# A change to a kernel

A Trainium2 kernel in raw Bass. Each change is traced through the code before it is run; then its result is given, and at the end why.

## The inputs

From the reference program:

~~~python
D_MODEL = 1024
BATCH = 1
SEQ = 1024
DEPTH = 1
DEC_BATCH = 8
DEC_SEQ = 16
PAST_LEN = 256
CHUNK = 64
D_RNN = D_MODEL
RNN_HEADS = 16
RNN_HEAD_DIM = D_RNN // RNN_HEADS
CONV_WIDTH = 4
RG_C = 8.0
D_SGU = D_MODEL
SGU_HEADS = 8
SGU_HEAD_DIM = D_SGU // SGU_HEADS
SGU_CHUNK = 128
D_FF = 2816
D_IN = 2 * D_RNN + 2 * D_SGU + 2 * D_MODEL
N_MOD = 9
EPS = 1e-6
kernel_name = 'hybrid_rglru_sgu_stream_step'
_drawn_inputs = setup_inputs
def setup_inputs(seed: int = 0) -> dict:
    key = jax.random.key(seed)
    ks = iter(jax.random.split(key, 48))
    def nrm(shape, scale):
        return jax.random.normal(next(ks), shape, jnp.float32) * scale
    L, D = DEPTH, D_MODEL
    inp = {}
    inp['x_prompt'] = nrm((BATCH, SEQ, D), 1.0)
    inp['x_sample'] = nrm((DEC_BATCH, DEC_SEQ, D), 1.0)
    inp['cache_conv'] = nrm((L, DEC_BATCH, CONV_WIDTH - 1, D_RNN), 1.0)
    inp['state_rglru'] = nrm((L, DEC_BATCH, D_RNN), 0.5)
    inp['c_prompt'] = nrm((BATCH, D), 1.0)
    inp['c_sample'] = nrm((DEC_BATCH, D), 1.0)
    inp['w_ada_final'] = nrm((D, 2 * D), 0.5 * D ** -0.5)
    inp['b_ada_final'] = nrm((2 * D,), 0.01)
    inp['g_final'] = 1.0 + nrm((D,), 0.02)
    inp['w_ada'] = nrm((L, D, N_MOD * D), 0.5 * D ** -0.5)
    inp['b_ada'] = nrm((L, N_MOD * D), 0.01)
    inp['g_ffn1'] = 1.0 + nrm((L, D), 0.02)
    inp['w_ffn1_gate'] = nrm((L, D, D_FF), D ** -0.5)
    inp['w_ffn1_up'] = nrm((L, D, D_FF), D ** -0.5)
    inp['w_ffn1_down'] = nrm((L, D_FF, D), D_FF ** -0.5)
    inp['g_mix'] = 1.0 + nrm((L, D), 0.02)
    inp['w_in'] = nrm((L, D, D_IN), D ** -0.5)
    inp['w_conv'] = nrm((L, CONV_WIDTH, D_RNN), CONV_WIDTH ** -0.5)
    inp['b_conv'] = nrm((L, D_RNN), 0.01)
    inp['w_rg_a'] = nrm((L, RNN_HEADS, RNN_HEAD_DIM, RNN_HEAD_DIM), RNN_HEAD_DIM ** -0.5)
    inp['b_rg_a'] = nrm((L, D_RNN), 0.01)
    inp['w_rg_x'] = nrm((L, RNN_HEADS, RNN_HEAD_DIM, RNN_HEAD_DIM), RNN_HEAD_DIM ** -0.5)
    inp['b_rg_x'] = nrm((L, D_RNN), 0.01)
    a_c = jax.random.uniform(next(ks), (L, D_RNN), jnp.float32, minval=0.9, maxval=0.999)
    s = a_c ** (1.0 / RG_C)
    inp['rg_lambda'] = jnp.log(s) - jnp.log1p(-s)
    inp['ln_v_g'] = 1.0 + nrm((L, D_SGU), 0.02)
    inp['ln_v_b'] = nrm((L, D_SGU), 0.01)
    inp['w_spatial'] = nrm((L, SGU_HEADS, SGU_CHUNK, SGU_CHUNK), SGU_CHUNK ** -0.5)
    inp['b_spatial'] = 1.0 + nrm((L, SGU_HEADS, SGU_CHUNK), 0.02)
    inp['w_out'] = nrm((L, D, D), D ** -0.5)
    inp['g_ffn2'] = 1.0 + nrm((L, D), 0.02)
    inp['w_ffn2_gate'] = nrm((L, D, D_FF), D ** -0.5)
    inp['w_ffn2_up'] = nrm((L, D, D_FF), D ** -0.5)
    inp['w_ffn2_down'] = nrm((L, D_FF, D), D_FF ** -0.5)
    return inp
def setup_inputs(seed=0):
    import zlib
    import numpy as np
    out = dict(_drawn_inputs(seed))
    spreads = {}
    factors = {'b_ada_final': 4.344,
     'g_final': 27.879,
     'g_ffn1': 8.0,
     'b_rg_a': 31.585,
     'b_rg_x': 8.0,
     'ln_v_g': 23.375,
     'ln_v_b': 45.931,
     'b_spatial': 198.806,
     'g_ffn2': 23.647}
    for name, (base, spread) in spreads.items():
        noise = np.random.default_rng([zlib.crc32(name.encode()), seed]).standard_normal(out[name].shape)
        drawn = base * np.exp(spread * noise) if base else spread * noise
        out[name] = __import__('jax').numpy.asarray(drawn.astype(out[name].dtype))
    for name, factor in factors.items():
        out[name] = (out[name] * factor).astype(out[name].dtype)
    return out
~~~

## The kernel

This version passes the check below. Parts that the changes do not touch are left out, as marked.

~~~python
import itertools
import numpy as np
import concourse.bass as bass
from concourse import mybir
F32 = mybir.dt.float32
F32R = mybir.dt.float32r
ALU = mybir.AluOpType
ACT = mybir.ActivationFunctionType
ds = bass.ds
P = 128
D = 1024
KT = D // P
KH = KT // 2
SEQ = 1024
NS, LS = 8, 16
NSEQ = 1 + NS
TOK = SEQ + NS * LS
# ... lines 18 to 20 left out
PH = SEQ // 2
NT = TOK // P
# ... lines 23 to 38 left out
GROUP = 32
SIDES = P // GROUP
# ... lines 41 to 45 left out
SHIFT1, SCALE1, GATE1, SHIFTM, SCALEM, GATEM, SHIFT2, SCALE2, GATE2, SHIFTF, SCALEF = range(11)
# ... lines 47 to 50 left out
A11, A21 = (0, 2), (1, 3)
S1, S2, A12, A22, S3, S4 = (4, 5), (6, 7), (8, 9), (10, 11), (12, 13), (14, 15)
O_B11, O_T1, O_T2, O_B21, O_T3, O_T4, O_B22 = range(7)
# ... lines 54 to 90 left out
FACTORS_MADE = {name: n for n, name in enumerate(
# ... lines 92 to 118 left out
def build(nc, ins, outs):
    cursor = [1152]
    def at(name, shape, dtype=F32, offset=None):
        size = 4 * int(np.prod(shape[1:]))
        if offset is None:
            offset = cursor[0]
            cursor[0] += -(-size // 32) * 32
        assert offset + size <= nc.sbuf_usable_end, name
        return nc.alloc_sbuf_tensor_at(name, shape, dtype, offset=offset, align_bytes=32)
    ident = at("ident", [P, P])
    ones = at("ones", [P, 8])
    ada = at("ada", [P, NADA, NSEQ])
    vecT = at("vecT", [P, NVEC])
    badaT = at("badaT", [P, NADA])
# ... lines 133 to 138 stand in the diff
    vstd = at("vstd", [P, NT + 1])
    bnst = at("bnst", [P, NT, 2, 6])
    fold = at("fold", [P, NSEQ])
# ... lines 142 to 144 left out
    base = cursor[0]
    SLOT = 4 * 2 * KH * PH
    ring_at = base + 7 * SLOT + 8192
    raw_at = ring_at + 32768
    s1_at = raw_at + 16384
    keep_at = s1_at + 4096
    spare_at = keep_at + 4096
# ... lines 152 to 157 stand in the diff
    wraw = at("wraw", [P, 2, 2, KH, 2 * P], offset=raw_at)
    s1 = at("s1", [P, 2, KH, P], offset=s1_at)
    x = at("x", [P, KT, TOK], offset=x_at)
    def over_x(name, k, half, dtype=F32):
        return at(name, [P, PH], dtype, offset=x_at + 4 * (TOK * k + half * PH))
    g11 = at("g11", [P, PH], offset=keep_at)
    h11 = at("h11", [P, PH], offset=keep_at + 2048)
# ... lines 165 to 169 left out
    ada_in = [over_x(f"ada_in{i}", *place) for i, place in enumerate(((3, 0), (7, 0), (6, 1), (7, 1)))]
# ... lines 171 to 199 left out
    acc = [n_acc[i % 2] for i in range(4)]
# ... lines 201 to 215 left out
    w_ada_sb = at("w_ada_sb", [P, 2 * FIRST, KT, HALF], offset=base)
    xrow = at("xrow", [P, NT, D], offset=base + 4 * SLOT)
    small_at = base + 4 * SLOT + 4 * NT * D
    vrow = at("vrow", [NVEC, P], offset=small_at)
    brow = at("brow", [NADA, P], offset=small_at + 512)
# ... lines 221 to 227 stand in the diff
    w_lo = at("w_lo", [P, RING, UNIT], F32R, offset=ring_at + 24576)
    raw = at("raw", [P, 2, UNIT], offset=ring_at + 49152)
    v_all = at("v_all", [P, NT, D], offset=base)
    row = 4 * TOK
    gg, ug, ww, ii, qn, rt, v_in = (at(name, [P, TOK], offset=base + row * i) for i, name in
                                    enumerate(("gg", "ug", "ww", "ii", "qn", "rt", "v_in")))
    sig = at("sig", [P, NCH, CH], offset=base + 7 * row)
    b_at = base + 7 * SLOT - 4096
# ... lines 236 to 241 left out
    xr = at("xr", [P, HIST + SEQ + NS * (HIST + LS) + 1], offset=spare_at + 16384)
# ... lines 243 to 258 left out
    rg_dram = nc.dram_tensor("rg_dram", [KT, P, 2 * P], F32).ap()
    h_dram = nc.dram_tensor("h_dram", [ROUNDS * 7 * P, 2, PH], F32).ap()
    hs_dram = nc.dram_tensor("hs_dram", [ROUNDS * P, 2, 2, P], F32).ap()
    def sem(name):
        return nc.alloc_semaphore(name)
# ... lines 264 to 272 left out
    x_spilled = sem("x_spilled")
    x_spilled_late = sem("x_spilled_late")
# ... lines 275 to 281 stand in the diff
    vn_stored = [sem(f"vn_stored{b}") for b in range(3)]
    v_loaded = sem("v_loaded")
# ... lines 284 to 288 left out
    x_turned = sem("x_turned")
    ada_mm = sem("ada_mm")
    ada_folded = sem("ada_folded")
    sumsq_mm = sem("sumsq_mm")
# ... lines 293 to 330 left out
    samples_act = sem("samples_act")
    w_lo_ready = sem("w_lo_ready")
    u_lo_ready = sem("u_lo_ready")
    u_sum = sem("u_sum")
    op_scaled = sem("op_scaled")
    op_sum = sem("op_sum")
# ... lines 337 to 350 left out
    mod_step = sem("mod_step")
    x_in = sem("x_in")
# ... lines 353 to 377 left out
    yrow_dve = sem("yrow_dve")
    tail_ready = sem("tail_ready")
# ... lines 380 to 386 stand in the diff
    ws_masked = sem("ws_masked")
    def samples(ap):
# ... lines 389 to 391 left out
    def per_sample(v, k):
        return ada[:, v * KT + k, 1:NSEQ].unsqueeze(2).broadcast_to([P, NS, LS])
    def per_sample_of(v, k, count):
        return ada[:, v * KT + k:v * KT + k + count, 1:NSEQ].unsqueeze(3).broadcast_to([P, count, NS, LS])
    def scaled_blocks(f, half, c):
        return NSQ * f + 4 * SCALED[f].index((half, c))
    def prompt_scalar(v, k):
        return ada[:, v * KT + k, 0:1]
# ... lines 400 to 404 left out
    def split_lo(dve, n, par, slot_):
        dve.wait_ge(w_hi_ready, n + 1)
        nc.vector.tensor_tensor(w_lo[:, slot_, :], raw[:, par, :], w_hi[:, slot_, :].bitcast(F32),
                                ALU.subtract).then_inc(w_lo_ready, 1)
# ... lines 409 to 430 left out
    def summed(f, g, i):
        return g * 8 + (f * ALL * 8 + i)
# ... lines 433 to 436 left out
    def no_round_before(f, g):
        return f == 0 and isinstance(g, int) and g == 0
# ... lines 439 to 459 left out
                return {"A11": raw_tile(m, 0, 0, n), "A21": raw_tile(m, 0, 1, n), "S1": s1[:, m, 0:n, :],
                        "S2": raw_tile(m, 0, 0, n), "A12": raw_tile(m, 1, 0, n), "A22": raw_tile(m, 1, 1, n),
                        "S3": raw_tile(m, 0, 1, n), "S4": raw_tile(m, 1, 0, n)}[name]
    def unit_hi(act, f, g, u):
# ... lines 464 to 469 left out
        else:
            which = {S1: (1, 2), S3: (3, 5), S2: (4, 6), S4: (7, 8)}
            act.wait_ge(u_sum, summed(f, g, next(c[m] for pair, c in which.items() if u in pair)))
# ... lines 473 to 479 left out
    def unit_lo(dve, f, g, u):
        n = depth(g)
# ... lines 482 to 488 stand in the diff
            m = i - 1
            dve.wait_ge(wraw_loaded[2 * m], loaded)
            dve.wait_ge(wraw_loaded[2 * m + 1], loaded)
            out, a, b, op = s1[:, m, 0:n, :], raw_tile(m, 0, 1, n), raw_tile(m, 1, 1, n), ALU.add
        elif i in (3, 5):
            m = (i - 3) // 2
            dve.wait_ge(u_lo_ready, made(f, g, A21[m]))
            dve.wait_ge(u_sum, summed(f, g, 1 + m))
            out, a, b, op = raw_tile(m, 0, 1, n), raw_tile(m, 0, 0, n), raw_tile(m, 0, 1, n), ALU.subtract
        elif i in (4, 6):
            m = (i - 4) // 2
            dve.wait_ge(u_lo_ready, made(f, g, A11[m]))
            dve.wait_ge(u_sum, summed(f, g, i - 1))
            out, a, b, op = raw_tile(m, 0, 0, n), s1[:, m, 0:n, :], raw_tile(m, 0, 0, n), ALU.subtract
# ... lines 503 to 511 stand in the diff
        kk = k if o in (O_B11, O_T1, O_T2, O_T3) else k + KH
        c = 1 if o in (O_T3, O_B22) else 0
        return x[:, kk, c * PH:(c + 1) * PH]
    def tile_rows(sp, t):
        rows = ins["x_prompt"].rearrange("b (n s) d -> s (b n) d", s=P)
        prompt = min(3 * t + 3, NT - 1)
        sp.dma_start(xrow[:, 3 * t:prompt, :], rows[:, 3 * t:prompt, :]).then_inc(x_loaded[t], 16)
        if prompt < 3 * t + 3:
            sp.dma_start(xrow[:, NT - 1, :], ins["x_sample"].rearrange("b s d -> (b s) d")).then_inc(x_loaded[t], 16)
    def xr_samples(t):
        return t[:, HIST + SEQ:HIST + SEQ + NS * (HIST + LS)].rearrange("p (b l) -> p b l", b=NS)
    block = nc.Block()
    with block:
        @block.sync
        def _(sp):
# ... lines 527 to 533 left out
            sp.dma_start(crow[0:1, :], ins["c_prompt"]).then_inc(c_loaded, 16)
            sp.dma_start(crow[1:NSEQ, :], ins["c_sample"]).then_inc(c_loaded, 16)
# ... lines 536 to 576 left out
                sp.dma_start(slot[name][:, 0:n, :, :].bitcast(F32), src).then_inc(slot_loaded[name], 16)
            def load_samples(group):
                q0, n = GROUPS[group]
# ... lines 580 to 585 stand in the diff
                    next_weights(f, g, 1, 0)
                    next_weights(f, g, 0, 1)
                    next_weights(f, g, 1, 1)
# ... lines 589 to 592 left out
                def stores_after(f_, g):
                    for i in range(3, 7):
                        store_stage(f_, g, i)
# ... lines 596 to 601 stand in the diff
                next_weights(f, g, 0, 1)
                next_weights(f, g, 1, 1)
                def after(event, rho=-1):
# ... lines 605 to 698 left out
            def spill(rows, stored, cols=slice(0, TOK)):
                sp.dma_start(x_dram[:, rows, cols], x[:, rows, cols]).then_inc(stored, 16)
# ... lines 701 to 705 left out
            sp.wait_ge(x_in, 8)
            spill(slice(0, KH), x_spilled, slice(0, PH))
            tile_rows(sp, 2)
            ada_half(2)
# ... lines 710 to 727 stand in the diff
                sp.dma_start(x_dram[:, rows, cols], x2[:, rows, cols]).then_inc(stored, 16)
            w_in = ins["w_in"].rearrange("o k n -> (o k) n")
            w_v = w_in.rearrange("(k p) n -> p k n", p=P)
            sp.wait_ge(x_written, XW_ROUND * (DOWN - 1))
            spill2(slice(0, KH), slice(0, SEQ), x_spilled)
            sp.wait_ge(u_sum, summed(0, ALL - 1, 6))
            for q in range(8):
# ... lines 735 to 739 left out
                if q == 3:
                    sp.wait_ge(x_written, XW_FFN1)
                    spill2(slice(KH, KT), slice(0, SEQ), x_spilled_late)
                    sp.wait_ge(xs_written, 2)
                    sp.dma_start(x_dram[:, :, SEQ:TOK], x2[:, :, SEQ:TOK]).then_inc(merged_stored, 16)
                if q == 5:
                    sp.wait_ge(xn_lo_ready, 2 * KT + 1)
                    sp.dma_start(lng[:, :], ins["ln_v_g"].broadcast_to([P, D])).then_inc(ws_loaded, 16)
                    sp.dma_start(lnb[:, :], ins["ln_v_b"].broadcast_to([P, D])).then_inc(ws_loaded, 16)
# ... lines 749 to 758 left out
            def mix_units(j):
# ... lines 760 to 766 left out
                unit_in(n + 3, 1, rg_dram.rearrange("k p n -> (k p) n")[ds(j * P, P), :], raw[:, 1, 0:2 * P])
# ... lines 768 to 770 left out
                sp.wait_ge(merged_ready, j + 1)
                sp.dma_start(merged_dram.rearrange("k p n -> (k p) n")[ds(j * P, P), :],
                             merged[:, :]).then_inc(merged_stored, 16)
# ... lines 774 to 780 stand in the diff
                sp.dma_start(vn_dram.rearrange("t p n -> p t n")[:, 3 * b:3 * b + 3, :], v_all[:, 3 * b:3 * b + 3, :])\
                  .then_inc(vn_stored[b], 16)
# ... lines 783 to 831 left out
            sp.dma_start(x_dram[:, 6:8, 0:PH], x[:, 6:8, 0:PH]).then_inc(x_spilled_late, 16)
            sp.wait_ge(x_written, XW_OUT)
            sp.wait_ge(x_spilled_late, 64)
            sp.dma_start(x_dram[:, 6:8, PH:TOK], x[:, 6:8, PH:TOK]).then_inc(x_spilled_late, 16)
# ... lines 836 to 859 left out
        def _(pool):
# ... lines 861 to 865 left out
            nc.gpsimd.affine_select(out=ident[:, :], in_=ident[:, :], compare_op=ALU.not_equal, fill=1.0,
                                    base=0, pattern=[[-1, P]], channel_multiplier=1).then_inc(const_ready, 1)
            def load_parts(f):
                pool.wait_ge(op_lo_ready, 28 * f + 28)
                for h in HALVES[f]:
                    if h < WADA_HALVES:
                        w, col = ins["w_ada"].rearrange("o k n -> (o k) n"), FIRST * D + h * HALF
                    else:
                        w, col = ins["w_ada_final"], (h - WADA_HALVES) * HALF
                    for r in range(PARTS):
                        n = h * PARTS + r
                        if n > PARTS * HALVES[f][0]:
                            pool.wait_ge(ada_mm, 2 * FIRST + n)
                        for s in range(SIDES):
# ... lines 880 to 888 stand in the diff
            pool.wait_ge(ws_loaded, 16 * (4 + NS))
            for w in (ws_raw, wd_raw):
                nc.gpsimd.affine_select(out=w[:, :, :], in_=w[:, :, :], compare_op=ALU.is_ge, fill=0.0,
                                        base=0, pattern=[[0, KT], [-1, P]], channel_multiplier=1)\
                  .then_inc(ws_masked, 1)
            with pool.Fori(0, KT) as j:
                pool.wait_ge(act_evicted, j * 21 + (2 * NT + 15))
                nc.gpsimd.tensor_tensor(ii[:, :], ii[:, :], xc[:, :], ALU.mult).then_inc(inputs_gated, 1)
                for c in range(NCH):
                    cols = slice(c * CH, (c + 1) * CH)
                    pool.wait_ge(act_evicted, j * 21 + (2 * NT + 16 + c))
                    nc.gpsimd.tensor_tensor(gg[:, cols], gg[:, cols], sig[:, c, :], ALU.mult).then_inc(branch_gated, 1)
            load_parts(1)
        @block.scalar
        def _(act):
# ... lines 904 to 929 left out
            def squares(i, lo, hi):
                src = x if i % 2 == 0 else x2
                for pos in range(lo, hi):
# ... lines 933 to 944 left out
                    nc.scalar.activation(dst, src[:, k, c * PH:(c + 1) * PH], ACT.Square).then_inc(squared, 1)
            def squares_of_samples(i):
# ... lines 947 to 951 left out
                nc.scalar.activation(sqs[i][:, :, :], src[:, :, SEQ:TOK], ACT.Square).then_inc(squared_s, 1)
            def scaled(c, k):
                wait_residual(3, c, k)
                blk_ = x2[:, k, c * PH:(c + 1) * PH]
                nc.scalar.activation(blk_, blk_, ACT.Identity, scale=prompt_scalar(SCALEF, k)).then_inc(y_scaled, 1)
            def root(i, c):
                act.wait_ge(sumsq_mm, summed_squares(i, c))
# ... lines 959 to 961 left out
            def row_squares(lo, hi):
                for t in range(lo, hi):
                    act.wait_ge(x_loaded[t // 3], 32 if t >= 6 else 16)
                    if t > 1:
                        act.wait_ge(sumsq_mm, t - 1)
                    nc.scalar.activation(spent[:, t % 2, :], xrow[:, t, :], ACT.Square, accum_out=nrst[:, t:t + 1])\
                      .then_inc(sumsq_mm, 1)
            def normalised(c, k):
                act.wait_ge(t_ready, c * KT + k + 1)
                nc.scalar.activation(xn_hi[:, k, c * PH:(c + 1) * PH], tbuf[:, k % 2, :], ACT.Identity,
                                     bias=prompt_scalar(SHIFTM, k)).then_inc(xn_hi_ready, 1)
# ... lines 973 to 975 left out
            def op_hi(f, o, tiles=slice(0, KH)):
                i = 2 * f
                v_shift = norm_scales(i)[0]
                if f == 0 and o in (O_B11, O_B21):
                    act.wait_ge(ada_ready, 2 if o == O_B11 else 4)
                elif f == 0 and o == O_T1:
                    act.wait_ge(ada_mm, 2)
                elif f == 0 and o == O_T3:
                    act.wait_ge(ada_mm, 5)
                elif f == 0 and o == O_T4:
                    act.wait_ge(ada_mm, 6)
                for k in range(tiles.start, tiles.stop):
                    dst = ops[:, o, 0, k, :]
                    if o in (O_B11, O_B21, O_B22):
                        act.wait_ge(op_scaled, scaled_blocks(f, *{O_B11: (0, 0), O_B21: (1, 0), O_B22: (1, 1)}[o]) + k + 1)
                        nc.scalar.activation(dst, op_block(o, k), ACT.Identity,
                                             bias=prompt_scalar(v_shift, k if o == O_B11 else k + KH))\
                          .then_inc(op_hi_ready, 1)
                    else:
                        act.wait_ge(op_sum, NSQ * f + {O_T1: 0, O_T2: 4, O_T3: 8, O_T4: 12}[o] + k + 1)
                        nc.scalar.activation(dst, op_block(o if o != O_T2 else O_T1, k), ACT.Copy)\
                          .then_inc(op_hi_ready, 1)
            def samples_hi(f, half=None):
                if f == 1:
                    act.wait_ge(xs_step, sample_steps(2) + 3)
                    nc.scalar.activation(xs_parts[:, 0, :, :], x[:, :, SEQ:TOK], ACT.Copy).then_inc(samples_act, 1)
                    return
                tiles = slice(half * KH, half * KH + KH)
                act.wait_ge(xs_step, 3 * half + 3)
                nc.scalar.activation(xs_parts[:, 0, tiles, :], xs_made[:, tiles, :], ACT.Copy).then_inc(samples_act, 1)
            def ffn(f):
# ... lines 1007 to 1016 left out
                def rows_of_half(g):
                    for h in half_of(f, g):
                        act.wait_ge(ada_mm, 2 * FIRST + PARTS * (h + 1))
                        act.wait_ge(ada_folded, 2 * FIRST + h)
                        nc.scalar.activation(ada_row[:, :], bank[ADA_BANK][:, :], ACT.Copy).then_inc(ada_row_ready, 1)
                def begin(g):
                    if not no_round_before(f, g) and (not isinstance(g, int) or g > 0):
                        act.wait_ge(stage_lo_ready, of_round(f, g - 1, 7, 4))
                    snap_up(g, 0, E_P1[0], g11[:, :], bank[XB[0]][:, :])
# ... lines 1026 to 1088 left out
                    stage(g, 5, h_sum, 3, g12)
                def opening_round():
                    op_hi(f, O_B11)
# ... lines 1092 to 1115 stand in the diff
                    samples_hi(f, 1)
                    unit_hi(act, f, 0, 10)
                    unit_hi(act, f, 0, 11)
                    op_hi(f, O_T2)
                    first_rows(4)
                    op_hi(f, O_T3)
                    unit_hi(act, f, 0, 12)
                    unit_hi(act, f, 0, 13)
                    op_hi(f, O_B22)
# ... lines 1125 to 1127 left out
                    first_rows(5)
                    op_hi(f, O_T4)
# ... lines 1130 to 1283 left out
            def tail_of(f):
# ... lines 1285 to 1335 left out
                act.wait_ge(x_spilled, 16 * 3)
# ... lines 1337 to 1341 left out
                nc.scalar.activation(xn_hi[:, :, SEQ:TOK], n_sqs[1][:, :, :], ACT.Copy).then_inc(xn_hi_ready, 1)
                v_split(4, E_P5[1])
                v_split(5, E_P3[1])
            def factor_copy(i, c):
                act.wait_ge(rstd_spread, 3 * i + (RANK[i][c] if i < 3 else 1))
                if c == 2:
                    nc.scalar.activation((acc_s if i > 0 else xs_factor)[:, :], bank[STAT[i][2]][:, P:2 * P], ACT.Copy).then_inc(samples_act, 1)
                else:
                    nc.scalar.activation(acc[i][:, c, :], bank[STAT[i][c]][:, :], ACT.Copy).then_inc(samples_act, 1)
# ... lines 1351 to 1353 left out
            def first_rows(n):
                act.wait_ge(ada_mm, n + 1)
                if n > 0:
                    act.wait_ge(ada_folded, n)
                nc.scalar.activation(ada_row[:, :], bank[FIRST_BANKS[n]][:, :], ACT.Copy)\
                  .then_inc(ada_row_ready, 1)
# ... lines 1360 to 1371 left out
            act.wait_ge(x_spilled_late, 16 * 3)
# ... lines 1373 to 1500 left out
        def _(dve):
# ... lines 1502 to 1507 left out
            def x_turned_in(t):
                for s in range(3):
                    for b in range(2):
                        dve.wait_ge(x_turned, 6 * t + 2 * s + b + 1)
                        tile = 3 * t + s
                        nc.vector.tensor_copy(
                            x[:, 4 * b:4 * b + 4, tile * P:(tile + 1) * P],
                            bank[TURN_BANKS[t][2 * s + b]][:, :].rearrange("p (k n) -> p k n", k=4)).then_inc(x_in, 1)
# ... lines 1516 to 1553 left out
            def scale_gain(v, lo=0, hi=KT):
                a = ada[:, v * KT + lo:v * KT + hi, :]
                g = vecT[:, gains[v] + lo:gains[v] + hi]
                nc.vector.scalar_tensor_tensor(a, a, 1.0, g.unsqueeze(2).broadcast_to([P, hi - lo, NSEQ]),
                                               ALU.add, ALU.mult).then_inc(mod_step, 1)
            def shift_difference(f):
                v = norm_scales(2 * f)[0]
                a = ada[:, v * KT:(v + 1) * KT, 0:1].rearrange("p k o -> p (k o)")
                nc.vector.tensor_tensor(dshift[:, 4 * f:4 * f + 4], a[:, KH:KT], a[:, 0:KH], ALU.subtract)\
                  .then_inc(mod_step, 1)
            def first_half(n):
                v, half = FIRST_HALVES[n]
                dve.wait_ge(ada_folded, n + 1)
                blocks = slice(v * KT + 4 * half, v * KT + 4 * half + 4)
                nc.vector.tensor_tensor(
                    ada[:, blocks, :],
                    bank[FIRST_BANKS[n]][:, 0:4 * NSEQ].rearrange("p (k n) -> p k n", k=4),
                    badaT[:, blocks].unsqueeze(2).broadcast_to([P, 4, NSEQ]), ALU.add).then_inc(ada_ready, 1)
# ... lines 1572 to 1584 left out
            def first_units(f):
# ... lines 1586 to 1590 left out
                weight_sum(dve, f, 0, 4)
# ... lines 1592 to 1595 left out
                weight_sum(dve, f, 0, 5)
                weight_sum(dve, f, 0, 6)
                unit_lo(dve, f, 0, 6)
                unit_lo(dve, f, 0, 7)
            def op_scale(f, kk, c):
                i = 2 * f
                dve.wait_ge(samples_act, FACTORS_MADE[i, c])
                if f == 0:
                    dve.wait_ge(mod_step, 1 if kk < KH else 2)
                    dve.wait_ge(*((x_spilled, x_spilled_late)[c], 16 if kk < KH else 32))
# ... lines 1606 to 1618 stand in the diff
                    nc.vector.scalar_tensor_tensor(op_block(O_T1, k), op_block(O_B22, k), sh, op_block(O_T1, k),
# ... lines 1620 to 1625 stand in the diff
                else:
                    dve.wait_ge(op_sum, NSQ * f + 4 + k + 1)
                    nc.vector.scalar_tensor_tensor(op_block(O_T4, k), op_block(O_T4, k), sh, op_block(O_T1, k),
                                                   ALU.add, ALU.subtract).then_inc(op_sum, 1)
            def op_lo(f, o, tiles=slice(0, KH)):
                v = norm_scales(2 * f)[0]
                for k in range(tiles.start, tiles.stop):
                    dve.wait_ge(op_hi_ready, 28 * f + 4 * HIGH_OPS[f].index(o) + k + 1)
                    hi, lo = ops[:, o, 0, k, :].bitcast(F32), ops[:, o, 1, k, :]
                    if o in (O_B11, O_B21, O_B22):
                        nc.vector.scalar_tensor_tensor(lo, op_block(o, k), prompt_scalar(v, k if o == O_B11 else k + KH),
                                                       hi, ALU.add, ALU.subtract).then_inc(op_lo_ready, 1)
                    else:
                        nc.vector.tensor_tensor(lo, op_block(o if o != O_T2 else O_T1, k), hi, ALU.subtract)\
                          .then_inc(op_lo_ready, 1)
            def samples_modulated(i, src, tmp, dst, rest=True):
                dve.wait_ge(samples_act, FACTORS_MADE[i, 2])
                rs = acc_s[:, :]
                nc.vector.tensor_tensor(tmp, src, rs.unsqueeze(1).broadcast_to([P, KT, P]),
                                        ALU.mult).then_inc(xs_step, 1)
# ... lines 1646 to 1649 left out
            def samples_scaled(i, tmp):
                dve.wait_ge(xs_step, sample_steps(i) + 1)
                nc.vector.tensor_tensor(samples_of(tmp), samples_of(tmp), per_sample_of(norm_scales(i)[1], 0, KT),
                                        ALU.mult).then_inc(xs_step, 1)
# ... lines 1654 to 1657 left out
            def first_samples(half):
                tiles = slice(half * KH, half * KH + KH)
                dve.wait_ge(samples_act, FACTORS_MADE[0, 2])
# ... lines 1661 to 1663 left out
                dve.wait_ge(mod_step, half + 1)
                dve.wait_ge(xs_step, 3 * half + 1)
                nc.vector.tensor_tensor(samples_of(xs_made[:, tiles, :]), samples_of(xs_made[:, tiles, :]),
                                        per_sample_of(SCALE1, half * KH, KH), ALU.mult).then_inc(xs_step, 1)
# ... lines 1668 to 1673 left out
            def first_samples_lo(half):
                tiles = slice(half * KH, half * KH + KH)
                dve.wait_ge(samples_act, FACTORS_MADE["hi", 0, half])
                nc.vector.tensor_tensor(xs_parts[:, 1, tiles, :], xs_made[:, tiles, :],
                                        xs_parts[:, 0, tiles, :].bitcast(F32), ALU.subtract).then_inc(xs_lo_ready, 1)
            def sample_operand(f):
                xs = x[:, :, SEQ:TOK]
                dve.wait_ge(samples_act, FACTORS_MADE["hi", f])
# ... lines 1682 to 1685 left out
            def ffn(f):
# ... lines 1687 to 1691 left out
                def stage(g, i, src):
                    dve.wait_ge(stage_hi_ready, of_round(f, g, 7, i + 1))
                    nc.vector.tensor_tensor(stage_lo[i % 3][:, :], src[:, :], stage_hi[i % 3][:, :].bitcast(F32),
                                            ALU.subtract).then_inc(stage_lo_ready, 1)
# ... lines 1696 to 1714 left out
                def sample_products(g):
                    dve.wait_ge(ffn_mm, done(f, g, E_K1[1]))
                    dve.wait_ge(sgate_act, of_round(f, g, 1, 1))
                    nc.vector.scalar_tensor_tensor(
                        hs_row, bank[SAMPLE_BANK][:, 2 * P:4 * P].rearrange("p (a l) -> p a l", a=2), 0.5, sgate,
                        ALU.mult, ALU.mult).then_inc(hs_ready, 1)
                def sample_low(g):
                    dve.wait_ge(hs_hi_ready, of_round(f, g, 1, 1))
                    nc.vector.tensor_tensor(hs_part(1),
                                            bank[SAMPLE_BANK][:, 0:2 * P].rearrange("p (a l) -> p a l", a=2),
                                            hs_part(0).bitcast(F32), ALU.subtract).then_inc(hs_lo_ready, 1)
                def quarter_sums(g):
                    dve.wait_ge(h_ready, of_round(f, g, 4, 4))
                    nc.vector.tensor_tensor(g11[:, :], h12[:, :], h11[:, :], ALU.subtract).then_inc(h_sum, 1)
                    nc.vector.tensor_tensor(g22[:, :], h22[:, :], h12[:, :], ALU.subtract).then_inc(h_sum, 1)
                    dve.wait_ge(h_sum, of_round(f, g, 4, 1))
                    nc.vector.tensor_tensor(g12[:, :], h22[:, :], g11[:, :], ALU.subtract).then_inc(h_sum, 1)
                    dve.wait_ge(h_sum, of_round(f, g, 4, 3))
                    nc.vector.tensor_tensor(g21[:, :], h21[:, :], g12[:, :], ALU.subtract).then_inc(h_sum, 1)
# ... lines 1734 to 1770 left out
                def second(g):
# ... lines 1772 to 1789 left out
                    weight_sum(dve, f, g + 1, 6)
# ... lines 1791 to 1801 left out
                def opening_round():
                    x_turned_in(2)
                    reciprocal(0, 1)
# ... lines 1805 to 1833 stand in the diff
                    first_samples_shifted(1)
                    for k in range(KH):
                        op_scale(f, k + KH, 1)
# ... lines 1837 to 1839 left out
                    for k in range(KH):
                        op_sum_(f, O_T2, k)
                    op_lo(f, O_T2)
                    weight_sum(dve, f, 0, 7)
                    weight_sum(dve, f, 0, 8)
                    for k in range(KH):
                        op_sum_(f, O_T3, k)
                    first_half(4)
                    op_lo(f, O_T3)
# ... lines 1849 to 1901 left out
                def sample_update(rr):
                    dve.wait_ge(srow_turned, 2 * f + rr + 1)
                    tmp = samples_of(stmp[rr][:, :, :])
                    nc.vector.tensor_tensor(
                        tmp, bank[SAMPLE_BANK + rr][:, :].rearrange("p (k b l) -> p k b l", k=4, b=NS),
                        per_sample_of(v_gate, 4 * rr, 4), ALU.mult).then_inc(gated_tmp, 1)
# ... lines 1908 to 1910 left out
                def down(rho):
# ... lines 1912 to 1955 left out
                    def last_of_first():
# ... lines 1957 to 2007 left out
                        nc.vector.tensor_tensor(xn_lo[:, :, SEQ:TOK], n_sqs[1][:, :, :],
                                                xn_hi[:, :, SEQ:TOK].bitcast(F32), ALU.subtract).then_inc(xn_lo_ready, 1)
# ... lines 2010 to 2240 left out
            def mix(j, ends=False):
# ... lines 2242 to 2329 left out
                for c in range(NCH):
                    cols = slice(c * CH, (c + 1) * CH)
                    dve.wait_ge(act_evicted, j * 21 + (2 * NT + 19 + c))
                    nc.vector.tensor_tensor(ug[:, cols], ug[:, cols], sig[:, c, :], ALU.mult).then_inc(gate_applied, 1)
# ... lines 2334 to 2337 left out
                nc.vector.tensor_tensor(gg[:, :], gg[:, :], qn[:, :], ALU.mult).then_inc(merge_step, 1)
# ... lines 2339 to 2356 left out
            for p in range(KT // 2 - 1):
# ... lines 2358 to 2364 left out
                if p == 0:
                    for o in range(2):
                        dve.wait_ge(w_hi_ready, U_OUT + 6 + o + 1)
                        nc.vector.tensor_tensor(w_last[:, 1, o, :], raw[:, o, :], w_last[:, 0, o, :].bitcast(F32),
                                                ALU.subtract).then_inc(w_lo_ready, 1)
# ... lines 2370 to 2377 left out
            dve.wait_ge(x_spilled, 96)
# ... lines 2379 to 2383 left out
            dve.wait_ge(x_spilled_late, 64)
# ... lines 2385 to 2390 left out
            dve.wait_ge(x_spilled_late, 80)
# ... lines 2392 to 2396 left out
        def _(pe):
# ... lines 2398 to 2403 left out
            def x_turn(t):
                pe.wait_ge(x_loaded[t], 16 * (1 + t // 2))
                for s in range(3):
                    for b in range(2):
                        if t == 1:
                            pe.wait_ge(x_in, 2 * s + b + 1)
                        elif t == 2:
                            pe.wait_ge(x_in, 12 if s < 2 else 12 + b + 1)
# ... lines 2412 to 2415 left out
                        last.then_inc(x_turned, 1)
# ... lines 2417 to 2424 left out
            def side(out, k, w):
                rows = slice(k % SIDES * GROUP, k % SIDES * GROUP + GROUP)
                return nc.tensor.matmul(out[rows, :], cT[:, k, :], w, start=k < SIDES, stop=k >= KT - SIDES,
                                        skip_group_check=True)
            def first_half(n, between=None):
                pe.wait_ge(ada_loaded[n], 16)
                if n == 1:
                    pe.wait_ge(rows_copied, 2)
                elif n in (2, 4, 5):
                    pe.wait_ge(ada_ready, (1, 3, 5)[(2, 4, 5).index(n)])
                for k in range(KT):
                    last = side(bank[FIRST_BANKS[n]], k, w_ada_sb[:, n, k, :])
                    if k == 1 and between is not None:
                        between()
                last.then_inc(ada_mm, 1)
# ... lines 2440 to 2445 left out
            def row_sums(i, c, srcs, opens, ends):
# ... lines 2447 to 2453 left out
                if ends:
                    last.then_inc(sumsq_mm, 1)
            def half_sums(i, c, first=0, last=NSQ):
                if i != 2:
                    pe.wait_ge(xs_written, i + c)
                elif c == 1:
                    pe.wait_ge(samples_act, FACTORS_MADE[2, 0])
# ... lines 2461 to 2471 left out
            def spread(i, c):
                pe.wait_ge(rstd_ready, 3 * i + RANK[i][c])
                for b in range(4 if c < 2 else 1):
                    col = NORM_COLS[c].start + b
                    place = b * P if c < 2 else P
                    last = nc.tensor.transpose(bank[STAT[i][c]][:, place:place + P],
                                               nrst[:, col:col + 1].broadcast_to([P, P]), ident[:, :])
                last.then_inc(rstd_spread, 1)
# ... lines 2480 to 2483 left out
            def first_factors():
                pe.wait_ge(x_in, 12)
# ... lines 2486 to 2493 left out
            def ffn(f):
                def units_ready(g, u):
                    pe.wait_ge(u_lo_ready, made(f, g, u))
                def prompt(g, u, o, out, first, last_, staged=False, between=None):
                    units_ready(g, u)
                    for k in range(KH):
                        if staged:
                            place = MADE_OPS[f].index(o)
                            pe.wait_ge(op_lo_ready, 28 * f + 4 * place + k + 1)
                        last = product(pe, out[:, :], u_hi[:, u % WRING, k * P:(k + 1) * P],
                                       u_lo[:, u % WRING, k * P:(k + 1) * P], ops[:, o, 0, k, :], ops[:, o, 1, k, :],
                                       first and k == 0, last_ and k == KH - 1)
                        if between is not None and k == 1:
                            between()
                    last.then_inc(ffn_mm, 1)
# ... lines 2509 to 2527 left out
                def part(h, r):
# ... lines 2529 to 2531 left out
                    last.then_inc(ada_mm, 1)
# ... lines 2533 to 2543 left out
                def hidden_turn(g):
                    pe.wait_ge(hs_ready, of_round(f, g, 1, 1))
                    for a in range(2):
                        last = nc.tensor.transpose(bank[SAMPLE_BANK][:, a * P:(a + 1) * P], hs_row[:, a, :],
                                                   ident[:, :])
# ... lines 2549 to 2561 stand in the diff
                    first_turn(3)
                    prompt(0, S1[0], O_T1, Z[0], True, False, True)
                    prompt(0, S1[1], O_T1, Z[1], True, False)
# ... lines 2565 to 2568 left out
                    first_half(4)
# ... lines 2570 to 2573 left out
                    first_half(5)
                    pe.wait_ge(snapped, snaps(f, 0, 3))
                    prompt(0, S3[0], O_T3, X[0], False, False, True, lambda: first_turn(5))
# ... lines 2577 to 2950 left out
            for k in range(KT):
                if k > 0:
                    pe.wait_ge(m_lo_ready, merged_count(k))
                rows = slice(k * P, (k + 1) * P)
# ... lines 2955 to 2966 left out
            for p in range(1, KT // 2):
                pe.wait_ge(w_lo_ready, U_OUT + 2 * p + 2)
                for c in range(NCH):
                    cols = slice(c * CH, (c + 1) * CH)
                    for o in range(2):
                        slot_ = wslot(U_OUT + 2 * p + o)
                        pe.wait_ge(x_written, XW_FFN1 + 6 * (p - 1) + 2 * c + o + 1)
                        for k in range(KT):
                            rows = slice(k * P, (k + 1) * P)
# ... lines 2976 to 3027 left out
def kernel(**inputs):
# ... lines 3029 to 3031 left out
    arrays, ins, outs = {}, {}, {}
    for name, a in inputs.items():
        arrays[f"in_{name}"] = np.ascontiguousarray(a)
        ins[name] = nc.dram_tensor(f"in_{name}", a.shape, F32, kind="ExternalInput").ap()
    for name, shape in _OUTS:
        outs[name] = nc.dram_tensor(f"out_{name}", shape, F32, kind="ExternalOutput").ap()
# ... lines 3038 to 3040 left out
~~~

## The check

Each version is built for the chip and then run in the instruction-level simulator with its race detector on. The run must end, and the outputs must be finite and agree with the reference within bounds. A version can fail by a data race, a semaphore race, a deadlock, NaN or inf, wrong values, a read of memory that it has not written, or a refusal by the build. The simulator fills memory that was never written with NaN and refuses most reads of bytes that still belong to an earlier tile.

## Change 1, to the kernel above

~~~diff
--- before.py
+++ after.py
@@ -133,6 +133,7 @@
     cT = at("cT", [P, KT, GROUP])
     histT = at("histT", [P, KT, 32])
     blk = at("blk", [P, 3])
+    zeros = at("zeros", [P, P // 2])
     epst = at("epst", [P, 8])
     tails = at("tails", [P, KT, TAIL])
     mv = at("mv", [P, NT, 2])
@@ -152,6 +153,7 @@
     x_at = (nc.sbuf_usable_end - 4 * KT * TOK) // 32 * 32
     assert spare_at + 2048 <= x_at
     ops = at("ops", [P, 7, 2, KH, PH], F32R, offset=base)
+    beside = at("beside", [P, KH, PH], offset=base + SLOT + SLOT // 2)
     xs_parts = at("xs_parts", [P, 2, KT, P], F32R, offset=base + 7 * SLOT)
     u_hi = at("u_hi", [P, WRING, KH * P], F32R, offset=ring_at)
     u_lo = at("u_lo", [P, WRING, KH * P], F32R, offset=ring_at + 16384)
@@ -221,7 +223,6 @@
     crow = at("crow", [NSEQ, D], offset=small_at + 1024)
     spw = at("spw", [P, 6, KT], offset=small_at + 5120)
     hrow = at("hrow", [32, D], offset=keep_at)
-    rg_sb = at("rg_sb", [P, KT, 2, P], offset=base + 5 * SLOT)
     xn_hi = at("xn_hi", [P, KT, TOK], F32R, offset=a_at)
     xn_lo = at("xn_lo", [P, KT, TOK], F32R, offset=a_at + 4 * KT * TOK)
     w_hi = at("w_hi", [P, RING, UNIT], F32R, offset=ring_at)
@@ -275,7 +276,6 @@
     c_loaded = sem("c_loaded")
     x_loaded = [sem(f"x_loaded{i}") for i in range(3)]
     rows_loaded = sem("rows_loaded")
-    rg_loaded = sem("rg_loaded")
     rg_stored = sem("rg_stored")
     ws_loaded = sem("ws_loaded")
     merged_stored = sem("merged_stored")
@@ -380,7 +380,9 @@
     const_ready = sem("const_ready")
     acc_added = sem("acc_added")
     const_step = sem("const_step")
-    rg_zeroed = sem("rg_zeroed")
+    zeros_ready = sem("zeros_ready")
+    gained = sem("gained")
+    kept_scaled = sem("kept_scaled")
     wd_zeroed = sem("wd_zeroed")
     inputs_gated = sem("inputs_gated")
     branch_gated = sem("branch_gated")
@@ -482,7 +484,7 @@
         dve.wait_ge(u_hi_ready, made(f, g, u))
         nc.vector.tensor_tensor(unit(u_lo, f, g, u, n), unit_source(u, n), unit(u_hi, f, g, u, n).bitcast(F32),
                                 ALU.subtract).then_inc(u_lo_ready, 1)
-    def weight_sum(dve, f, g, i):
+    def weight_sum(dve, f, g, i, engine=nc.vector):
         n = depth(g)
         loaded = g * 16 + (f * ALL + 1) * 16
         if i in (1, 2):
@@ -503,9 +505,9 @@
         else:
             m = i - 7
             dve.wait_ge(u_lo_ready, made(f, g, A12[m]))
-            dve.wait_ge(u_sum, summed(f, g, 4 + 2 * m))
+            dve.wait_ge(u_sum, summed(f, g, 6 if no_round_before(f, g) else 4 + 2 * m))
             out, a, b, op = raw_tile(m, 1, 0, n), raw_tile(m, 1, 0, n), raw_tile(m, 0, 0, n), ALU.subtract
-        nc.vector.tensor_tensor(out, a, b, op).then_inc(u_sum, 1)
+        engine.tensor_tensor(out, a, b, op).then_inc(u_sum, 1)
     def norm_scales(i):
         return ((SHIFT1, SCALE1), (SHIFTM, SCALEM), (SHIFT2, SCALE2), (SHIFTF, SCALEF))[i]
     def op_block(o, k):
@@ -580,6 +582,16 @@
                 src = hs_dram.rearrange("(q p) m a t -> p q m a t", p=P)[:, q0:q0 + n]
                 which = (0, 1, 2, 1)[group]
                 sp.dma_start(hs_in[group][:, 0:n].bitcast(F32), src).then_inc(hs_loaded[which], 16)
+            def gate_blocks(gate):
+                if gate == 0:
+                    sp.wait_ge(zeros_ready, 1)
+                blocks = rg_dram.rearrange("k p (g n) -> p k g n", g=2)
+                heads = ins[("w_rg_a", "w_rg_x")[gate]].rearrange("o (k h) i j -> h i (o k) j", h=2)
+                for h in range(2):
+                    rows, diag, off = (slice(64 * b, 64 * b + 64) for b in (h, h, 1 - h))
+                    sp.dma_start(blocks[rows, :, gate, diag], heads[h]).then_inc(rg_stored, 16)
+                    sp.dma_start(blocks[rows, :, gate, off], zeros[rows, :].unsqueeze(1).broadcast_to([64, KT, 64]))\
+                      .then_inc(rg_stored, 16)
             def ffn(f):
                 def round_(g):
                     next_weights(f, g, 0, 0)
@@ -596,6 +608,8 @@
                 for g in range(ROUNDS - 1):
                     round_(g)
                     stores_after(f, g)
+                    if f == 0 and g in (2, 3):
+                        gate_blocks(g - 2)
                 g = ROUNDS - 1
                 next_weights(f, g, 0, 0)
                 next_weights(f, g, 1, 0)
@@ -710,18 +724,14 @@
             weights(0, 0, 0, 1)
             weights(0, 0, 1, 1)
             ada_half(3)
+            sp.wait_ge(x_spilled, 16)
+            spill(slice(KH, KT), x_spilled, slice(0, PH))
             sp.wait_ge(x_in, 2 * NT)
             spill(slice(0, KH), x_spilled_late, slice(PH, TOK))
-            sp.wait_ge(x_spilled, 16)
-            spill(slice(KH, KT), x_spilled, slice(0, PH))
+            sp.wait_ge(x_spilled_late, 16)
+            spill(slice(KH, KT), x_spilled_late, slice(PH, TOK))
             sp.wait_ge(sumsq_mm, 9)
             ada_half(4)
-            sp.wait_ge(x_spilled_late, 16)
-            spill(slice(KH, KT), x_spilled_late, slice(PH, TOK))
-            sp.wait_ge(rg_loaded, 64)
-            sp.dma_start(rg_dram.rearrange("k p n -> p k n"),
-                         rg_sb[:, :, :, :].rearrange("p k g n -> p k (g n)")).then_inc(rg_stored, 16)
-            sp.wait_ge(rg_stored, 16)
             ada_half(5)
             ffn(0)
             def spill2(rows, cols, stored):
@@ -774,7 +784,7 @@
             n = U_MIX
             for q, sec in ((0, 0), (1, 1), (2, 2)):
                 unit_in(n + q, q % 2, columns(w_in, sec * D), wide(q % 2))
-            sp.wait_ge(rg_stored, 16)
+            sp.wait_ge(rg_stored, 16 * 8)
             unit_in(n + 3, 1, rg_dram[0], raw[:, 1, 0:2 * P])
             def store_vn(b):
                 sp.wait_ge(vn_ready, 3 * b + 3)
@@ -880,9 +890,21 @@
                             k = r * SIDES + s
                             pool.dma_start(ada_in[s][:, :], w[k * P:(k + 1) * P, col:col + HALF])\
                                 .then_inc(part_loaded, 16)
-            pool.wait_ge(x_turned, 12)
-            pool.wait_ge(sumsq_mm, 6)
-            nc.gpsimd.memset(rg_sb[:, :, :, :], 0.0).then_inc(rg_zeroed, 1)
+            nc.gpsimd.memset(zeros[:, :], 0.0).then_inc(zeros_ready, 1)
+            pool.wait_ge(u_sum, 2)
+            for i in range(3, 7):
+                weight_sum(pool, 0, 0, i, nc.gpsimd)
+            pool.wait_ge(samples_act, FACTORS_MADE[0, 1])
+            pool.wait_ge(mod_step, 1)
+            pool.wait_ge(op_scaled, scaled_blocks(0, 0, 1) + KH)
+            pool.wait_ge(x_spilled_late, 16)
+            for k in range(KH):
+                blk_ = x[:, k, PH:SEQ]
+                nc.gpsimd.tensor_scalar(blk_, blk_, prompt_scalar(SCALE1, k), None, ALU.mult).then_inc(gained, 1)
+            for k in range(KH):
+                blk_ = x[:, k, PH:SEQ]
+                pool.wait_ge(gained, k + 1)
+                nc.gpsimd.tensor_tensor(blk_, blk_, acc[0][:, 1, :], ALU.mult).then_inc(kept_scaled, 1)
             load_parts(0)
             pool.wait_ge(xn_lo_ready, 2 * KT + 1)
             nc.gpsimd.memset(wd_raw[:, :, :], 0.0).then_inc(wd_zeroed, 1)
@@ -1092,24 +1114,18 @@
                     row_squares(6, NT)
                     root(0, 1)
                     root(0, 2)
-                    begin(0)
+                    factor_copy(0, 1)
+                    factor_copy(0, 2)
                     unit_hi(act, f, 0, 4)
                     unit_hi(act, f, 0, 5)
+                    first_rows(2)
+                    begin(0)
+                    op_hi(f, O_T1)
+                    samples_hi(f, 0)
                     begin_up(0)
-                    factor_copy(0, 1)
-                    factor_copy(0, 2)
-                    act.wait_ge(rg_zeroed, 1)
-                    for gate, name in enumerate(("w_rg_a", "w_rg_x")):
-                        for h in range(2):
-                            src = ins[name].rearrange("o (k h) i j -> h i (o k) j", h=2)[h]
-                            act.dma_start(rg_sb[64 * h:64 * h + 64, :, gate, 64 * h:64 * h + 64], src)\
-                               .then_inc(rg_loaded, 16)
-                    op_hi(f, O_T1)
-                    first_rows(2)
-                    samples_hi(f, 0)
+                    first_rows(3)
                     unit_hi(act, f, 0, 6)
                     unit_hi(act, f, 0, 7)
-                    first_rows(3)
                     unit_hi(act, f, 0, 8)
                     unit_hi(act, f, 0, 9)
                     op_hi(f, O_B21)
@@ -1606,13 +1622,19 @@
                 blk_ = x[:, kk, c * PH:(c + 1) * PH]
                 nc.vector.scalar_tensor_tensor(blk_, blk_, prompt_scalar(norm_scales(i)[1], kk), acc[i][:, c, :],
                                                ALU.mult, ALU.mult).then_inc(op_scaled, 1)
+            def first_scaled_beside():
+                dve.wait_ge(samples_act, FACTORS_MADE[0, 1])
+                dve.wait_ge(ada_mm, 2)
+                for k in range(KH):
+                    nc.vector.scalar_tensor_tensor(beside[:, k, :], x[:, k, PH:SEQ], prompt_scalar(SCALE1, k),
+                                                   acc[0][:, 1, :], ALU.mult, ALU.mult).then_inc(op_scaled, 1)
             def op_sum_(f, o, k):
                 v = norm_scales(2 * f)[0]
                 sh = prompt_scalar(v, k + KH)
                 if o == O_T1:
                     dve.wait_ge(op_scaled, scaled_blocks(f, 0, 1) + k + 1)
-                    nc.vector.tensor_tensor(op_block(O_B11, k), op_block(O_T3, k), op_block(O_B11, k),
-                                            ALU.subtract).then_inc(op_sum, 1)
+                    nc.vector.tensor_tensor(op_block(O_B11, k), beside[:, k, :] if f == 0 else op_block(O_T3, k),
+                                            op_block(O_B11, k), ALU.subtract).then_inc(op_sum, 1)
                 elif o == O_T2:
                     dve.wait_ge(op_scaled, scaled_blocks(f, 1, 1) + k + 1)
                     dve.wait_ge(op_sum, NSQ * f + k + 1)
@@ -1620,6 +1642,8 @@
                                                    ALU.add, ALU.subtract).then_inc(op_sum, 1)
                 elif o == O_T3:
                     dve.wait_ge(mod_step, 3 if f == 0 else 6)
+                    if f == 0:
+                        dve.wait_ge(kept_scaled, k + 1)
                     nc.vector.scalar_tensor_tensor(op_block(O_T3, k), op_block(O_B22, k),
                                                    dshift[:, 4 * f + k:4 * f + k + 1], op_block(O_T3, k),
                                                    ALU.add, ALU.subtract).then_inc(op_sum, 1)
@@ -1805,29 +1829,26 @@
                     reciprocal(0, 2)
                     weight_sum(dve, f, 0, 1)
                     weight_sum(dve, f, 0, 2)
+                    first_scaled_beside()
+                    for k in range(KH):
+                        op_sum_(f, O_T1, k)
                     unit_lo(dve, f, 0, 4)
                     unit_lo(dve, f, 0, 5)
-                    for k in range(KH):
-                        op_scale(f, k, 1)
-                    for k in range(KH):
-                        op_sum_(f, O_T1, k)
                     first_samples(0)
                     first_samples_shifted(0)
                     op_lo(f, O_T1)
                     first_samples_lo(0)
-                    for i in range(3, 7):
-                        weight_sum(dve, f, 0, i)
                     first_half(2)
                     dve.wait_ge(ada_ready, 3)
                     scale_gain(SCALE1, KH, KT)
-                    unit_lo(dve, f, 0, 6)
-                    unit_lo(dve, f, 0, 7)
                     for k in range(KH):
                         op_scale(f, k + KH, 0)
                     first_samples(1)
                     first_half(3)
                     dve.wait_ge(ada_ready, 4)
                     shift_difference(0)
+                    unit_lo(dve, f, 0, 6)
+                    unit_lo(dve, f, 0, 7)
                     unit_lo(dve, f, 0, 8)
                     unit_lo(dve, f, 0, 9)
                     op_lo(f, O_B21)
@@ -2549,13 +2570,14 @@
                     last.then_inc(hs_turned, 1)
                 def opening_round():
                     X, Z, W = ([bank[b] for b in pair] for pair in (XB, ZB, WB))
-                    prompt(0, A11[0], O_B11, X[0], True, False, True)
+                    def other_factors():
+                        pe.wait_ge(x_in, 2 * NT)
+                        spread(0, 1)
+                        spread(0, 2)
                     x_turn(2)
+                    prompt(0, A11[0], O_B11, X[0], True, False, True, other_factors)
+                    first_half(2)
                     prompt(0, A11[1], O_B11, X[1], True, False)
-                    pe.wait_ge(x_in, 2 * NT)
-                    spread(0, 1)
-                    spread(0, 2)
-                    first_half(2)
                     first_half(3, lambda: first_turn(2))
                     pe.wait_ge(xs_lo_ready, 1)
                     samples_in(0, 0)
~~~

### Trace

1. The hunks in order.
 - `zeros` [P,64] is added at the cursor (256 bytes); `beside` [P,KH,PH] at `base + SLOT + SLOT // 2`; `rg_sb`, `rg_loaded`, `rg_zeroed` go; `zeros_ready`, `gained`, `kept_scaled` come.
 - `weight_sum` gains an engine, and sums 7 and 8 wait for `u_sum` 6 in the first round.
 - SP: `gate_blocks` writes `rg_dram` by eight DMAs; spills are reordered; the rg store is dropped; the `rg_stored` wait becomes 128.
 - Pool: memset of `zeros`, weight sums 3 to 6, in-place scaling of `x[:, 0:4, PH:SEQ]`.
 - ACT: factor copies, `first_rows`, `begin`, `begin_up` are reordered; the rg DMAs go.
 - DVE: `first_scaled_beside` replaces `op_scale(f, k, 1)` for k below KH; T1 reads `beside`; T3 waits `kept_scaled`; `unit_lo` 6, 7 move later.
 - PE: `x_turn(2)` goes first, spreads sit inside the first product, `first_half(2)` precedes A11[1].

2. Space. `zeros` moves `base` by 256 bytes. The totals depend on left-out declarations (lines 142 to 144, `TAIL`, `NVEC`) and on `sbuf_usable_end`, so no sum can be formed; the growth is small. `beside` takes 4*4*512 = 8192 bytes, and SLOT is 16384, so it is exactly the lo half of `ops` slot 1 (O_T1).

3. Who else uses those bytes? `w_ada_sb[:, 1]` is 8*512*4 = 16384 bytes at `base + SLOT`, read by PE's `first_half(1)`. `dve.wait_ge(ada_mm, 2)` covers that read. Next, `op_lo(f, O_T1)` overwrites block k of `beside`. It waits for `op_hi_ready`, ACT's `op_hi` waits for `op_sum` k+1, and that is the increment of the instruction that read `beside[:, k]`. No overwrite can come early.

4. Does `first_scaled_beside` miss waits that `op_scale` had? It drops `mod_step` and `x_spilled_late`. It no longer writes x, so the spill wait is not needed for it. For the written x: `samples_act` at FACTORS_MADE[0, 1] follows `factor_copy(0, 1)`, which follows PE's `spread`, which follows `pe.wait_ge(x_in, 2 * NT)`, 18 turned blocks. For SCALE1, B11's `op_scale(0, k, 0)` waits `mod_step` 1; B11's parts must precede `x_turned_in(2)` on DVE, since formerly PE consumed them, staged, before `x_turn(2)`. That wait on the same in-order queue covers this read.

5. Pool writes x blocks 0 to 3, columns 512 to 1023. Readers: `beside` (wait `op_scaled` at the block start plus KH = 4) and the spill (`x_spilled_late` 16). The second late spill is issued only after SP waits for 16, so 16 cannot be made of mixed increments. Pool to Pool: the second pass waits `gained` k+1, as the Trainium skill's GPSIMD page asks of a dependent Pool pair where cores differ. All operands are SBUF. The DVE T3 sum waits `kept_scaled` k+1: k=0 at 1, k=3 at 4. The value is (x*scale)*factor in both forms.

6. `u_sum` now has two incrementing engines. Can increments be confused? DVE makes 1 and 2; Pool waits 2. Sum 3 waits 1, sum 4 waits 3, sum 5 waits 2, sum 6 waits 5; Pool issues them in turn, giving 3, 4, 5, 6. DVE sum 7 waits 6, and so does 8. No DVE increment can land between Pool's. Without the changed constant, sum 7 would have waited 4.

7. Data of these sums: sum 3 overwrites `raw_tile(0,0,1)` after A21[0] is made; sum 4 overwrites `raw_tile(0,0,0)` after sum 3 and A11[0]. `s1` is read by Pool at 4 and 6; DVE's next-round write of `s1` stands behind the wait for 6. The loads are covered because sums 1 and 2 waited for `wraw_loaded` and the unit makers preceded.

8. Spills. x_in 8 means tiles 0 to 3, both halves, so x[:, 4:8, 0:512] is complete when the earlier second spill goes out. `x_spilled` 16 is waited before it and `op_scale` later asks 32. `ada_half(4)` and `ada_half(5)` write bytes of `xrow` (slots 4 and 5, rows 0 to 7); x_in 18 and `sumsq_mm` 9 both precede them. The old `rg_stored` wait protected only `rg_sb` in slot 5, which is gone.

9. `gate_blocks`: destination [64, 8, 64], `heads[h]` [64, 8, 64], zeros broadcast [64, 8, 64]. For h=0 rows 0:64, diag 0:64, off 64:128; for h=1 the mirror. Two gates times two halves times two DMAs is 8, or 128 increments, covering every element. D_FF = 2816 at 256 columns a round gives 11 rounds, so g = 2 and 3 both occur in `range(ROUNDS - 1)`. `zeros_ready` guards the source, written early on Pool, never rewritten.

10. Does PE's order deadlock? `x_turn(2)` needs x_in 12, from DVE before its `x_turned_in(2)`. A11[0] runs two blocks, then needs x_in 18 and `rstd_ready`; DVE's reciprocals need ACT's roots, which precede the factor copies. ACT then wants unit 4 and 5 sums (DVE 1, 2) and `ada_mm` 3 from `first_half(2)`, now before A11[1]. `begin(0)` needs only A11[0]; `begin_up` needs A11[1], which depends on no later ACT work. PE's `first_turn(2)` needs `first_rows(2)`, before `begin`; `samples_in` needs `samples_hi`, before `begin_up`; `first_turn(3)` needs `first_rows(3)`, right after. DVE's `first_half(3)` then gets its fold, and `unit_lo` 6, 7 follow ACT's `unit_hi` 6, 7 and Pool's sums. No cycle.

11. PSUM banks. Could `x_turn(2)` before A11[0] strike X[0]? Earlier the turn ran after X[0] had been opened and while it still accumulated, so the turn banks exclude it. The spreads likewise ran after both X banks were open. `first_half(2)` still follows x_in 18 and both spreads, and waits `ada_ready` 1. The bank tables are left out, but no pairing newly loses a wait.

12. Order of `samples_act`: copies (0,1), (0,2), then `samples_hi(f, 0)`, the same as before, so FACTORS_MADE holds. `first_rows` keeps 2 then 3. `g11` is written later than before, so the early `hrow` bytes are no nearer.

13. No fault emerges. The riskiest access is Pool's in-place scaling of x beside the spill and `beside`; `pool.wait_ge(x_spilled_late, 16)` with the `op_scaled` wait closes it, and `kept_scaled` closes its reader. What remains open is the unsummed 256 bytes and the left-out bank tables. The forecast is a pass.

Verdict before the run: it passes the check (chance of passing: 82 in 100).

### Result

The version passed the check. It also gave the right result on a Trainium2 chip.

## Why change 1 passed

A near version failed with a semaphore race:

~~~text
SemaphoreRace: Activation (I-1708) waits for semaphore $200 u_sum >= 2, which can be met by Pool (I-1411) (incremented it to 2) and also by Pool (I-1411) (incremented it to 2), DVE (I-5773) (incremented it to 3), Pool (I-1414) (incremented it to 4), Pool (I-1417) (incremented it to 5): on hardware the wait may pass after either.
~~~

From that version to this one:

~~~diff
--- before.py
+++ after.py
@@ -892,4 +892,5 @@
                                 .then_inc(part_loaded, 16)
             nc.gpsimd.memset(zeros[:, :], 0.0).then_inc(zeros_ready, 1)
+            pool.wait_ge(u_sum, 2)
             for i in range(3, 7):
                 weight_sum(pool, 0, 0, i, nc.gpsimd)
~~~

The easiest break is `u_sum`, which now has two incrementing engines in round 0. DVE issues `weight_sum` 1 and 2, and Pool issues 3 to 6. Sum 3's own wait on `u_sum` is for `summed(f, g, 1 + m)` with m = 0, which is 1. On that wait alone, once its other waits are met, Pool could post 2 before DVE finished sum 2. The line `pool.wait_ge(u_sum, 2)` holds Pool until both DVE increments are in, so Pool posts only 3, 4, 5 and 6. The wait for 6 in sums 7 and 8 keeps DVE's next increments behind those.

The near version lacks only that line. Its message has an Activation wait for `u_sum >= 2` met by Pool I-1411 raising it to 2, with DVE I-5773 raising it to 3. Likely these are `unit_hi` for `S1[1]`, Pool's sum 3 and DVE's sum 2: `unit_hi` takes the wait from `S1: (1, 2)`. That Activation read could then start before `s1[:, 1]` is written. Before the change all these sums ran on DVE in queue order.

The deciding rule, that an increment which a wait does not count but which could supply a count in place of one it counts must be ordered after that wait or after the increments it counts, agrees with the message. No run of the near version on a chip is shown.

The trace in hindsight. The forecast was right. Step 6 decided it: "DVE makes 1 and 2; Pool waits 2", with Pool giving 3 to 6. It did not name the Activation wait for 2 that this protects.

Step 10 is false in "`x_turn(2)` needs x_in 12, from DVE before its `x_turned_in(2)`": for s = 2 the code waits `12 + b + 1`, that is 13 and 14, which come from `x_turned_in(2)` itself. No cycle follows, since DVE needs only `x_turned` 13 and 14 for them.

Step 4's order of B11's parts, step 9's 11 rounds, and steps 2 and 11's space and banks rested on left-out lines. The pass settles the space and, for the simulator, the banks.

To carry over. When part of a chain of sums moves to a second engine that increments the same semaphore, check each wait on it, other engines' included, for whether the new engine's first increment can supply a count meant for the old engine.
